# A change to a kernel

A Trainium2 kernel in raw Bass. Each change is traced through the code before it is run; then its result is given, and at the end why.

## The inputs

From the reference program:

~~~python
D_MODEL = 1024
BATCH = 1
SEQ = 1024
DEPTH = 1
DEC_BATCH = 8
DEC_SEQ = 8
PAST_LEN = 256
PAGE_SIZE = 128
HEAD_DIM = 64
N_HEADS = D_MODEL // HEAD_DIM
H_A = (3 * N_HEADS) // 8
G_B = N_HEADS // 4
H_C = N_HEADS - H_A - G_B
W_A = H_A * HEAD_DIM
W_B = G_B * HEAD_DIM
W_C = H_C * HEAD_DIM
MIX_WIDTH = W_A + W_B + W_C
GDN_CONV = 4
GDN_CHUNK = 64
CHUNK = 128
FOX_QBLOCK = 128
D_FF = 2816
FFN_CONV = 3
N_IN = 4 * W_A + 2 * H_A + 2 * W_B + 3 * W_C + H_C
EPS = 1e-6
NEG_INF = -1e30
kernel_name = 'hymba_gdn_gmlp_fox_convffn_step'
~~~

The reference program's inputs, by name, type and shape:

~~~text
x_prompt: float32 [1, 1024, 1024]
x_sample: float32 [8, 8, 1024]
state_gdn_conv: float32 [1, 8, 3, 1152]
state_gdn_S: float32 [1, 8, 6, 64, 64]
cache_fox_k: float32 [1, 20, 128, 6, 64]
cache_fox_v: float32 [1, 20, 128, 6, 64]
cache_fox_logf: float32 [1, 20, 128, 6]
state_ffn_conv: float32 [1, 8, 2, 5632]
page_table: int32 [8, 2]
c_prompt: float32 [1, 1024]
c_sample: float32 [8, 1024]
w_ada: float32 [1, 1024, 6144]
b_ada: float32 [1, 6144]
g_pre_mix: float32 [1, 1024]
g_post_mix: float32 [1, 1024]
g_pre_ffn: float32 [1, 1024]
g_post_ffn: float32 [1, 1024]
w_in: float32 [1, 1024, 3218]
w_out: float32 [1, 1024, 1024]
gdn_conv_w: float32 [1, 4, 1152]
gdn_A_log: float32 [1, 6]
gdn_dt_bias: float32 [1, 6]
gdn_norm_g: float32 [1, 64]
chunk_ln_g: float32 [1, 256]
chunk_ln_b: float32 [1, 256]
chunk_w_s: float32 [1, 4, 128, 128]
chunk_b_s: float32 [1, 4, 128]
fox_f_bias: float32 [1, 6]
w_up: float32 [1, 1024, 5632]
ffn_conv_w: float32 [1, 3, 5632]
w_down: float32 [1, 2816, 1024]
~~~

## The kernel

This version passes the check below. Parts that the changes do not touch are left out, as marked.

~~~python
from contextlib import ExitStack
import concourse.bass as bass
import numpy as np
from concourse import mybir
F32 = mybir.dt.float32
BF16 = mybir.dt.bfloat16
F32R = mybir.dt.float32r
I32 = mybir.dt.int32
ACT = mybir.ActivationFunctionType
ALU = mybir.AluOpType
AX = mybir.AxisListType
P = 128
D = 1024
KD = D // P
SEQ = 1024
NT = SEQ // P
NBATCH = 8
SSEQ = 8
NSAMP = NBATCH * SSEQ
TOK = SEQ + NSAMP
# ... lines 21 to 29 left out
KF = D_FF // P
# ... lines 31 to 43 left out
C_ID = 0
# ... lines 45 to 123 left out
    def __init__(self, eng, sem, base=0):
        self.eng, self.sem, self.base, self.n = eng, sem, base, 0
    def link(self, ins, K=None):
# ... lines 127 to 135 left out
    for sem, n in waits:
# ... lines 137 to 146 left out
    def sem(name, ahead=0):
        taken.append(nc.alloc_semaphore(name=name))
        if ahead:
            nc.sync.sem_inc(taken[-1], ahead)
        return taken[-1]
    return sem
def flat(ap):
    return ap.rearrange("p a n -> p (a n)")
class Kernel:
    pass
def modulation(nc, ctx, K):
    with ExitStack() as own:
        sem = stage_semaphores(nc, own)
        sb = lambda n, s, d=F32: own.enter_context(nc.sbuf_tensor(n, s, d))
# ... lines 161 to 167 left out
        ps = [own.enter_context(nc.psum_tensor(f"mod_ps{i}", [P, 512], F32)) for i in range(2)]
# ... lines 169 to 227 left out
        def _(act):
            act.wait_ge(c_in, 16)
            act.activation(csT[:], cT[:], ACT.Silu).then_inc(c_silu, 1)
            def evict(g, k, first):
# ... lines 232 to 235 left out
                act.activation(mr[:, k], ps[k][0:NSEQ, :], ACT.Copy).then_inc(mod_out, 1)
# ... lines 237 to 242 left out
        def _(dve):
# ... lines 244 to 249 left out
            for n, (shift, scale) in enumerate(((0, 1), (3, 4))):
                dve.scalar_tensor_tensor(
                    K.gain[:, n], modT[:, scale * KD:(scale + 1) * KD, :], 1.0,
                    K.gpre[:, n, :].unsqueeze(2).broadcast_to([P, KD, NSEQ]), ALU.add, ALU.mult).then_inc(g_done, 1)
# ... lines 254 to 273 left out
def token_projection(nc, ctx, K):
    with ExitStack() as own:
        sem = stage_semaphores(nc, own)
        sb = lambda n, s, d=F32: own.enter_context(nc.sbuf_tensor(n, s, d))
        xt = K.xt
        junk = sb("tp_junk", [P, D])
        hs = sb("tp_hs", [P, 2, KD, P])
        uv = sb("tp_uv", [P, 2, 2 * W_B])
        ss = sb("tp_ss", [P, 2, 4])
# ... lines 283 to 297 left out
        x_in = K.x_in
        small_in = sem("tp_small_in")
        sumsq, ms_set, r_set, xn_set, x_turned = sem("sumsq"), sem("ms_set"), sem("r_set"), sem("xn_set"), sem("x_turned")
# ... lines 301 to 305 left out
        half_set, ws_set, v_out, cv_out = sem("half_set"), sem("ws_set"), sem("v_out"), sem("cv_out")
# ... lines 307 to 311 left out
        def _(sp):
            def load(t, k, rows=P):
                sp.dma_start(xt[0:rows, k], K.x[bass.ds(t * P, rows)]).then_inc(x_in[k], 16)
# ... lines 315 to 318 left out
            def step(t, k, rows, nxt):
# ... lines 320 to 327 left out
                sp.dma_start(K.scr_tok[bass.ds(t * P, rows)], tok[0:rows, k]).then_inc(tok_out[k], 16)
# ... lines 329 to 353 left out
        def _(pool):
            pool.memset(mhalf[:], -0.5).then_inc(half_set, 1)
            pool.wait_ge(half_set, 1)
# ... lines 357 to 362 left out
            def stage(t, k, rows):
                wait_apart(pool, K, (sumsq, t + 1))
                pool.tensor_scalar(ss[0:rows, k, 1:2], ss[0:rows, k, 0:1], 1.0 / D, EPS, ALU.mult, ALU.add).then_inc(ms_set, 1)
                pool.wait_ge(ms_set, t + 1)
                pool.tensor_tensor(ss[0:rows, k, 2:3], ss[0:rows, k, 1:2], mhalf[0:rows], ALU.pow).then_inc(r_set, 1)
            def copy_h(t, k, rows):
                pool.wait_ge(h_set, t + 1)
                pool.tensor_copy(K.hT[:, :, bass.ds(t * P, rows)], hs[:, k, :, 0:rows]).then_inc(h_copied, 1)
            def step(t, k, rows, nxt):
# ... lines 372 to 376 left out
                pool.tensor_scalar(mv[0:rows, 2:3], mv[0:rows, 1:2], EPS, None, ALU.add).then_inc(ln_v, 1)
# ... lines 378 to 382 left out
        def _(act):
            def stage(t, k, rows):
                act.wait_ge(x_in[k], 8 * (t - k) + 16)
                act.activation(junk[0:rows], xt[0:rows, k], ACT.Square, accum_out=ss[0:rows, k, 0:1]).then_inc(sumsq, 1)
                act.wait_ge(r_set, t + 1)
                act.activation(xt[0:rows, k], xt[0:rows, k], ACT.Copy, scale=ss[0:rows, k, 2:3]).then_inc(xn_set, 1)
            def step(t, k, rows, nxt):
# ... lines 390 to 399 left out
                act.activation(v_of(t, rows), psV[0:rows, 0:W_C].rearrange("p (j b d) -> p j b d", j=PAIRS, b=2),
                               ACT.Copy).then_inc(vc_set, 1)
            tiles(act, stage, step)
        @block.vector
        def _(dve):
# ... lines 405 to 419 left out
            def step(t, k, rows, nxt):
# ... lines 421 to 436 left out
                dve.tensor_tensor(v, v, lnb[0:rows], ALU.add).then_inc(vln_set, 1)
# ... lines 438 to 445 left out
        def _(pe):
# ... lines 447 to 453 left out
            def gemm(t, ps, k, rows, part, sem_):
# ... lines 455 to 481 left out
def feature_projection(nc, ctx, K):
    with ExitStack() as own:
        sem = stage_semaphores(nc, own)
        sb = lambda n, s, d=F32: own.enter_context(nc.sbuf_tensor(n, s, d))
        RING = 4
# ... lines 487 to 503 left out
        ps = [own.enter_context(nc.psum_tensor(f"fp_ps{i}", [P, 3, 512], F32)) for i in range(2)]
# ... lines 505 to 512 left out
        sq_set, n_mm, r_set = sem("fp_sq_set"), sem("fp_n_mm"), sem("fp_r_set")
# ... lines 514 to 522 left out
        def _(sp):
# ... lines 524 to 528 left out
            for i in range(FT):
# ... lines 530 to 538 left out
                if 0 <= a < FT_A:
                    sp.wait_ge(silu_set, a + 1)
                    sp.dma_start(K.scr_qkv[:, a], yb[:, a % 3]).then_inc(q_out[a % 3], 16)
                    if a < NQK:
                        sp.wait_ge(r_set, 3 * a + 3)
# ... lines 544 to 557 left out
        def _(pe):
            def norm(a, p):
                c, w = PIECES[p]
                if p < 2:
                    pe.wait_ge(sq_set, a + 1)
                    after(pe, r_set, 3 * a)
                else:
                    pe.wait_ge(r_set, 3 * a + 1)
# ... lines 566 to 572 left out
            for i in range(FT):
# ... lines 574 to 576 left out
                for kk in range(KD):
# ... lines 578 to 587 left out
                    if 0 <= t <= NT and kk == 1:
                        if t == 0:
                            pe.wait_ge(row_dve, 10)
                            pe.wait_ge(row_in, 32)
                            pe.wait_ge(r_set, 3 * NQK)
# ... lines 593 to 619 left out
        def _(act):
            act.wait_ge(zero_set, 3)
            def evict(i):
# ... lines 623 to 627 left out
                act.activation(zs[:, k, :, TAPS_A - 1:], ps[1 - k][:, 2, 0:NSAMP].rearrange("p (b s) -> p b s", s=SSEQ),
                               ACT.Copy).then_inc(fm_out, 1)
            def silu(i):
                act.wait_ge(conv_set, i + 1)
                act.activation(yb[:, i % 3], yb[:, i % 3], ACT.Silu).then_inc(silu_set, 1)
                if i < NQK:
                    act.wait_ge(silu_set, i + 1)
                    after(act, n_mm, 3 * (i - 1))
                    act.activation(sq[:, i % 2], yb[:, i % 3], ACT.Square).then_inc(sq_set, 1)
# ... lines 637 to 655 left out
            for c in range(FT_C):
# ... lines 657 to 664 left out
                act.activation(K.qkc[:, c, SEQ:TOK], ps[i % 2][:, 2, 0:NSAMP], ACT.Copy, scale=scale).then_inc(fm_out, 1)
# ... lines 666 to 670 left out
        def _(dve):
# ... lines 672 to 694 left out
            def norm(a):
                after(dve, r_out[a % 2], 16 * (a // 2))
                for p, (c, w) in enumerate(PIECES):
                    dve.wait_ge(n_mm, 3 * a + p + 1)
                    dve.tensor_scalar(rb[:, a % 2, c:c + w], N_BANK[p][0:2, 0:w], EPS, float(HD) if a < PAIRS else 1.0, ALU.add, ALU.mult)\
                        .then_inc(r_set, 1)
# ... lines 701 to 729 left out
def forgetting_attention(nc, ctx, K):
    with ExitStack() as own:
        sem = stage_semaphores(nc, own)
        sb = lambda n, s, d=F32: own.enter_context(nc.sbuf_tensor(n, s, d))
# ... lines 734 to 744 left out
        c16_set, s_mm, at_chain, max_set, p_set, t_mm, pt_act, pt_dve, pv_mm, dg_set, o_act, o_dve = (
            sem("fa_" + n) for n in "c16_set s_mm at_chain max_set p_set t_mm pt_act pt_dve pv_mm dg_set o_act o_dve".split())
# ... lines 747 to 763 left out
        def spread(eng, n):
# ... lines 765 to 772 left out
            else:
                eng.activation(dst, src, ACT.Copy).then_inc(pt_act, 1)
        def output(eng, q, hh):
# ... lines 776 to 780 left out
            else:
                eng.activation(dst, src, ACT.Copy).then_inc(o_act, 1)
# ... lines 783 to 840 left out
        def _(act):
            def exp(u, hh):
# ... lines 843 to 845 left out
                act.activation(p, p, ACT.Exp, bias=st[:, u % 2, hh, 1:2], accum_out=st[:, u % 2, hh, 2:3]).then_inc(p_set, 1)
# ... lines 847 to 858 left out
        def _(dve):
            dve.tensor_copy(c16[:], K.cst[:, C_ID:C_ID + 2 * P]).then_inc(c16_set, 1)
# ... lines 861 to 875 left out
            def scale(u, hh):
                dve.wait_ge(p_set, 2 * u + hh + 1)
                chain.link(dve.reciprocal(st[:, u % 2, hh, 3:4], st[:, u % 2, hh, 2:3]))
                dve.tensor_scalar(dg[:, u % 2, hh, :], K.ident, st[:, u % 2, hh, 3:4], None, ALU.mult).then_inc(dg_set, 1)
# ... lines 880 to 891 left out
def cached_attention(nc, ctx, K):
    with ExitStack() as own:
        sem = stage_semaphores(nc, own)
        sb = lambda n, s, d=F32: own.enter_context(nc.sbuf_tensor(n, s, d))
# ... lines 896 to 915 left out
        clear, clear_d, q_set, d_set, ca_exp, ca_norm, ca_chain = (
            sem("ca_" + n) for n in "clear clear_d q_set d_set exp norm chain".split())
        ca_s, ca_p, ca_t, ca_pt, ca_v, ca_om, ca_o, ca_out = (
            sem("ca_" + n, 1) for n in "s p t pt v om o out".split())
        block = own.enter_context(nc.Block())
        @block.sync
        def _(sp):
            sp.dma_start(table[:], K.page_table).then_inc(table_in, 16)
            sp.wait_ge(table_in, 16)
            def load(b, k):
                after(sp, ca_v, b)
                for pg in range(NPAGE):
                    v = sp.value_load(table[0:1, bass.ds(b * NPAGE + pg, 1)], min_val=0, max_val=NPOOL - 1)
                    rows = slice(pg * PAGE, (pg + 1) * PAGE)
                    sp.dma_start(kp[:, k, :, rows], K.ckT[bass.ds(v, 1)].rearrange("a p j n -> (a p) j n")).then_inc(page_in[k], 16)
                    sp.dma_start(vp[:, k, pg, :], K.cv[bass.ds(v, 1)].rearrange("a p n -> (a p) n")).then_inc(page_in[k], 16)
                    sp.dma_start(lf[:, k, rows], K.clf[bass.ds(v, 1)].rearrange("a p n -> (a p) n")).then_inc(page_in[k], 16)
# ... lines 933 to 939 left out
        def _(pool):
# ... lines 941 to 943 left out
            def stage(b, k):
# ... lines 945 to 954 left out
                pool.tensor_copy(mk[:, k, PAST:KEYS], K.cst[0:R, bass.ds(b * NSAMP + C_CAUS, NSAMP)]).then_inc(q_set, 1)
# ... lines 956 to 1000 left out
        def _(act):
            with act.Fori(0, NBATCH // 2) as i:
                for k in range(2):
                    b = 2 * i + k
                    act.wait_ge(ca_p, b + 2)
                    act.activation(pb[:, k], pb[:, k], ACT.Exp, bias=st[:, k, 1:2], accum_out=st[:, k, 2:3]).then_inc(ca_exp, 1)
                for k in range(2):
# ... lines 1008 to 1011 left out
                    act.activation(pt[0:NSAMP, k, NPAGE, :], psT[k][0:NSAMP, NPAGE * R:3 * R], ACT.Copy).then_inc(ca_pt, 1)
# ... lines 1013 to 1047 left out
def delta_rule(nc, ctx, K):
    with ExitStack() as own:
        sem = stage_semaphores(nc, own)
        sb = lambda n, s, d=F32: own.enter_context(nc.sbuf_tensor(n, s, d))
# ... lines 1052 to 1081 left out
        ss = sb("dr_ss", [P, 3, H])
# ... lines 1083 to 1089 left out
        Q = {(0, 0): bank[0], (1, 0): bank[1], (0, 1): bank[2], (1, 1): bank[3]}
        bank_k, bank_v = bank[4], bank[5]
        A, B = bank[0:2], bank[2:4]
        C = bank[4:8]
        (dc_in, s0_in, init, m16_set, kv_mm, kv_out, e_mm, e_set, g_mm, la_set, sub_chain, sub_set, bt_init) = (
            sem("dr_" + n) for n in "dc_in s0_in init m16_set kv_mm kv_out e_mm e_set g_mm la_set sub_chain sub_set bt_init".split())
        (ex_set, ex0_set, x_mm, x_set, y_mm, t_set, tt_set, tt6_set, kq_mm, r_set, r_chain, oq_set, vn_mm, vn_set, s_mm, o_mm,
         s2_set, s_set, osb_set, sq_set, red_set, rn_chain, rn_set, oo_set, og_set, ot_mm, h_set) = (
            sem("dr_" + n) for n in ("ex_set ex0_set x_mm x_set y_mm t_set tt_set tt6_set kq_mm r_set r_chain oq_set vn_mm vn_set s_mm "
                                     "o_mm s2_set s_set osb_set sq_set red_set rn_chain rn_set oo_set og_set ot_mm h_set").split())
        sk_mm, sk_set, pick_set, st_mm, s0_scaled, s0_set, s_out = (
            sem("dr_" + n) for n in "sk_mm sk_set pick_set st_mm s0_scaled s0_set s_out".split())
        g_in, la_out, la_in = ([sem(f"dr_{n}{k}") for k in range(3)] for n in ("g_in", "la_out", "la_in"))
# ... lines 1103 to 1128 left out
        def _(sp):
            sp.dma_start(dc[:], K.dcst_d).then_inc(dc_in, 16)
            def load(i):
                n, c0 = SIZE[i], START[i]
                after(sp, g_mm, 4 * (i - 2))
                sp.dma_start(stg[:, i % 3, :, 0:n], K.scr_qkv[:, :, c0:c0 + n]).then_inc(g_in[i % 3], 16)
# ... lines 1135 to 1161 left out
            def again(i):
# ... lines 1163 to 1170 left out
                sp.dma_start(stg[:, i % 3, 0:2 * PAIRS, 0:n], K.scr_qkv[:, 0:2 * PAIRS, c0:c0 + n]).then_inc(g_in[i % 3], 16)
# ... lines 1172 to 1215 left out
        def _(pool):
# ... lines 1217 to 1247 left out
            def norm(i):
                n = SIZE[i]
                pool.wait_ge(red_set, i + 1)
                pool.tensor_scalar(ss[0:n, 1], ss[0:n, 0], 1.0 / HD, EPS, ALU.mult, ALU.add).then_inc(rn_chain, 1)
                pool.wait_ge(rn_chain, i + 1)
                pool.tensor_tensor(ss[0:n, 2], ss[0:n, 1], mhalf[0:n], ALU.pow).then_inc(rn_set, 1)
            def gate(i):
# ... lines 1255 to 1257 left out
                pool.tensor_tensor(flat(oo[0:n]), flat(oo[0:n]), tok[0:n, i % 2, 0:W_A], ALU.mult).then_inc(og_set, 1)
# ... lines 1259 to 1283 left out
        def _(pe):
            def turn_kv(i):
                n = SIZE[i]
                pe.wait_ge(g_in[i % 3], 16 * (i // 3 + 1))
# ... lines 1288 to 1292 left out
            def decays(i):
                n, c0 = SIZE[i], START[i]
                mask = mk16 if n == P else mk8
                for b, (e, x, nh) in enumerate(BANK):
                    after(pe, la_set, 4 * (i - 1) + b + 1)
                    ps = Q[e, x]
# ... lines 1299 to 1368 left out
            def state_products(i):
                n = SIZE[i]
                pe.wait_ge(g_in[i % 3], 16 * ((NP + i) // 3 + 1))
# ... lines 1372 to 1382 left out
            def new_values(i):
                n = SIZE[i]
                ps = C[2] if i else C[3]
                pe.wait_ge(r_set, i + 1)
# ... lines 1387 to 1396 left out
            def outputs(i):
                n = SIZE[i]
                ps = C[2] if i else C[3]
# ... lines 1400 to 1422 left out
            def sample_states():
                pe.wait_ge(s0_in, 16)
                pe.wait_ge(kv_out, 2 * NP)
                pe.wait_ge(g_in[0], 16 * 4)
# ... lines 1427 to 1488 left out
        def _(act):
# ... lines 1490 to 1520 left out
            def values(i):
# ... lines 1522 to 1526 left out
                act.activation(flat(vn[0:n]), (C[2] if i else C[3])[0:n, 0:W_A], ACT.Copy).then_inc(vn_set, 1)
            def square(i):
# ... lines 1529 to 1531 left out
                act.activation(sq[0:n], osb[0:n], ACT.Square).then_inc(sq_set, 1)
            def mixed(i):
                n, c0 = SIZE[i], START[i]
                act.wait_ge(ot_mm, i + 1)
                act.activation(K.hT[:, 0:3, c0:c0 + n], C[0][:, 0:3 * n].rearrange("p (j c) -> p j c", j=3), ACT.Copy).then_inc(h_set, 1)
                act.activation(K.hT[:, 3:5, c0:c0 + n], C[1][:, 0:2 * n].rearrange("p (j c) -> p j c", j=2), ACT.Copy).then_inc(h_set, 1)
# ... lines 1538 to 1569 left out
        def _(dve):
# ... lines 1571 to 1589 left out
            def t_of(i, l, g):
# ... lines 1591 to 1593 left out
                dve.tensor_tensor(T[:, i % 2, g::2], T[:, i % 2, g::2], a, ALU.subtract).then_inc(t_set, 1)
                dve.wait_ge(y_mm, 10 * p + 4 * l + 2 * g + 2)
                dve.tensor_tensor(TT[:, i % 2, g::2], TT[:, i % 2, g::2], b, ALU.subtract).then_inc(tt_set, 1)
            def residual(i):
# ... lines 1598 to 1600 left out
                if i:
                    for e in range(2):
                        ps = C[e][:, 0:192].rearrange("p (h d) -> p h d", h=G3)
# ... lines 1604 to 1608 left out
                dve.tensor_tensor(R[0:n], bv[0:n, i], R1[0:n], ALU.subtract).then_inc(r_set, 1)
                if i:
                    for e in range(2):
                        ps = C[e][:, 192:384].rearrange("p (h d) -> p h d", h=G3)
# ... lines 1613 to 1616 left out
            def scaled(i):
# ... lines 1618 to 1620 left out
                dve.tensor_tensor(oo[0:n], osb[0:n], by_head(ss[0:n, 2], n), ALU.mult).then_inc(oo_set, 1)
            def out(i):
# ... lines 1623 to 1627 left out
                dve.tensor_tensor(flat(osb[0:n]), flat(oq[0:n]), (C[2] if i else C[3])[0:n, 0:W_A], ALU.add).then_inc(osb_set, 1)
            def state(i):
                dve.wait_ge(s_mm, i)
                dve.wait_ge(s2_set, i)
                dve.tensor_tensor(S[:], S2[:], C[3][:, 0:PAIRS * HD].rearrange("p (j v) -> p j v", j=PAIRS), ALU.add).then_inc(s_set, 1)
            def sums(i):
                n = SIZE[i]
                dve.wait_ge(sq_set, i + 1)
                after(dve, rn_set, i)
                dve.tensor_reduce(ss[0:n, 0], sq[0:n], AX.X, ALU.add).then_inc(red_set, 1)
# ... lines 1638 to 1650 left out
            for j in range(PAIRS):
                dve.wait_ge(st_mm, 2 * j + 2)
                dve.wait_ge(s0_scaled, j + 1)
                dve.tensor_tensor(S0[:, j], S0[:, j], C[j][:].rearrange("p (b v) -> p b v", b=NBATCH), ALU.add).then_inc(s0_set, 1)
# ... lines 1655 to 1670 left out
def output_projection(nc, ctx, K):
    with ExitStack() as own:
        sem = stage_semaphores(nc, own)
        sb = lambda n, s, d=F32: own.enter_context(nc.sbuf_tensor(n, s, d))
# ... lines 1675 to 1678 left out
        x1 = sb("op_x1", [P, 2, D])
        xn = sb("op_xn", [P, 2, D])
        junk = sb("op_junk", [P, D])
        ss = sb("op_ss", [P, 2, 8])
        mhalf = sb("op_mhalf", [P, 1])
        gg = sb("op_gg", [P, 2, D])
# ... lines 1685 to 1688 left out
        (g_in, staged, mm, sq_set, r_chain, r_set, x1_chain, x1_set, sq1_set, r1_set, xn_set, turned, h2_set, h2_chain,
         gg_set, half_set, hi_set, lo_set) = (sem("op_" + n) for n in (
             "g_in staged mm sq_set r_chain r_set x1_chain x1_set sq1_set r1_set xn_set turned h2_set h2_chain gg_set "
             "half_set hi_set lo_set").split())
        x_in = [sem("op_x_in0"), sem("op_x_in1")]
# ... lines 1694 to 1704 left out
        def _(sp):
            for kk in range(KD):
                sp.dma_start(wo[:, kk], K.w_out_d[:, kk]).then_inc(w_in[kk], 16)
            sp.dma_start(gp[:], K.gpost_d[0:1].broadcast_to([P, D])).then_inc(g_in, 16)
            sp.dma_start(gg[:, 0], K.scr[0:1, 2 * D:3 * D].broadcast_to([P, D])).then_inc(g_in, 16)
            for b in range(NBATCH):
                sp.dma_start(gg[b * SSEQ:(b + 1) * SSEQ, 1], K.scr[b + 1:b + 2, 2 * D:3 * D].broadcast_to([SSEQ, D]))\
                    .then_inc(g_in, 16)
            def step(t, k, rows):
                after(sp, x1_set, t - 1)
                sp.dma_start(xt[0:rows, k], K.x[bass.ds(t * P, rows)]).then_inc(x_in[k], 16)
            tiles(sp, step)
        @block.gpsimd
        def _(pool):
            pool.memset(mhalf[:], -0.5).then_inc(half_set, 1)
            pool.wait_ge(half_set, 1)
            def stage(t, k, rows):
                after(pool, mm, t - 1)
                pool.tensor_copy(ms[:, k, :, 0:rows], K.hT[:, :, bass.ds(t * P, rows)]).then_inc(staged, 1)
            def step(t, k, rows):
                for i, (ready, out) in enumerate(((sq_set, r_set), (sq1_set, r1_set))):
                    c = 4 * i
                    wait_apart(pool, K, (ready, t + 1))
                    pool.tensor_scalar(ss[0:rows, k, c + 1:c + 2], ss[0:rows, k, c:c + 1], 1.0 / D, EPS, ALU.mult, ALU.add)\
                        .then_inc(r_chain, 1)
                    pool.wait_ge(r_chain, 2 * t + i + 1)
                    pool.tensor_tensor(ss[0:rows, k, c + 2:c + 3], ss[0:rows, k, c + 1:c + 2], mhalf[0:rows], ALU.pow)\
                        .then_inc(out, 1)
            def lo(t, rows):
                pool.wait_ge(hi_set, t + 1)
                pool.tensor_tensor(K.h_lo[:, :, bass.ds(t * P, rows)], h_of[rows][:, :, 0:rows],
                                   K.h_hi[:, :, bass.ds(t * P, rows)], ALU.subtract).then_inc(lo_set, 1)
# ... lines 1737 to 1757 left out
        def _(pe):
            def gemm(t, k, rows):
# ... lines 1760 to 1767 left out
                last.then_inc(mm, 1)
# ... lines 1769 to 1785 left out
        def _(act):
            def step(t, k, rows):
                act.wait_ge(mm, t + 1)
                act.activation(junk[0:rows], psO[k][0:rows, :], ACT.Square, accum_out=ss[0:rows, k, 0:1]).then_inc(sq_set, 1)
                act.wait_ge(x1_set, t + 1)
                act.activation(junk[0:rows], x1[0:rows, k], ACT.Square, accum_out=ss[0:rows, k, 4:5]).then_inc(sq1_set, 1)
                act.dma_start(K.scr_x[bass.ds(t * P, rows)], x1[0:rows, k]).then_inc(x1_out[k], 16)
                act.wait_ge(r1_set, t + 1)
                after(act, turned, t - 1)
                act.activation(xn[0:rows, k], x1[0:rows, k], ACT.Copy, scale=ss[0:rows, k, 6:7]).then_inc(xn_set, 1)
            def hi(t, rows):
                act.wait_ge(h2_set, t + 1)
                act.activation(K.h_hi[:, :, bass.ds(t * P, rows)], h_of[rows][:, :, 0:rows], ACT.Copy).then_inc(hi_set, 1)
# ... lines 1799 to 1811 left out
        def _(dve):
            dve.wait_ge(g_in, 16 * (2 + NBATCH))
            dve.tensor_tensor(gg[:, 0], gg[:, 0], gp[:], ALU.mult)
            dve.tensor_tensor(gg[0:NSAMP, 1], gg[0:NSAMP, 1], gp[0:NSAMP], ALU.mult).then_inc(gg_set, 1)
            dve.wait_ge(gg_set, 1)
            def residual(t, k, rows):
                dve.wait_ge(r_set, t + 1)
# ... lines 1819 to 1825 left out
                dve.wait_ge(x_in[k], 8 * (t - k) + 16)
                dve.tensor_tensor(x1[0:rows, k], x1[0:rows, k], xt[0:rows, k], ALU.add).then_inc(x1_set, 1)
# ... lines 1828 to 1851 left out
def ffn_up(nc, ctx, K, yT):
    with ExitStack() as own:
        sem = stage_semaphores(nc, own)
        sb = lambda n, s, d=F32: own.enter_context(nc.sbuf_tensor(n, s, d))
        RING = 2
        NTILE = 2 * KF
        wu = sb("fu_w", [P, RING, KD, P])
        w_hi = sb("fu_whi", [P, RING, KD, P], F32R)
        w_lo = sb("fu_wlo", [P, RING, KD, P], F32R)
# ... lines 1861 to 1866 left out
        ps = [own.enter_context(nc.psum_tensor(f"fu_ps{i}", [P, 3, 512], F32)) for i in range(2)]
        w_in = [sem(f"fu_w_in{k}") for k in range(RING)]
        w_hi_set, w_lo_set, small_in, mm, out, halo, chain_s, gelu_set, y_set, zero_set, st_out = (sem("fu_" + n) for n in (
# ... lines 1870 to 1879 left out
        def _(sp):
# ... lines 1881 to 1884 left out
            with sp.Fori(1, NTILE // RING) as i:
                for k in range(RING):
                    sp.wait_ge(w_lo_set, RING * (i - 1) + k + 1)
                    sp.dma_start(wu[:, k], K.w_up_d[bass.ds(RING * i + k, 1)].rearrange("a p k n -> (a p) k n"))\
# ... lines 1889 to 1894 left out
        def _(pe):
            def tile(i, slot):
                pe.wait_ge(w_hi_set, i + 1)
                after(pe, out, i - 1)
                for kk in range(KD):
                    for h in (K.h_hi, K.h_lo):
                        for n, (c, size) in enumerate(COLS):
                            pe.matmul(ps[slot][:, n, 0:size], w_hi[:, slot, kk, :], h[:, kk, c:c + size],
                                      start=(kk == 0 and h is K.h_hi), stop=False)
                pe.wait_ge(w_lo_set, i + 1)
                for kk in range(KD):
                    for n, (c, size) in enumerate(COLS):
                        last = pe.matmul(ps[slot][:, n, 0:size], w_lo[:, slot, kk, :], K.h_hi[:, kk, c:c + size],
                                         start=False, stop=(kk == KD - 1))
                last.then_inc(mm, 1)
            pairs(pe, tile)
        @block.gpsimd
        def _(pool):
            for k in range(2):
                pool.memset(zp[:, k, 0:TAPS_F - 1], 0.0).then_inc(zero_set, 1)
            def split(i, k):
                pool.wait_ge(w_hi_set, i + 1)
                after(pool, mm, i - 1)
                pool.tensor_tensor(w_lo[:, k], wu[:, k], w_hi[:, k], ALU.subtract).then_inc(w_lo_set, 1)
            def tile(i, k):
                after(pool, conv_set, i)
                pool.tensor_copy(zs[:, k, :, 0:TAPS_F - 1], prev[:, bass.ds(i, 1)].rearrange("p a b n -> p (a b) n"))\
# ... lines 1922 to 1924 left out
                pool.tensor_copy(flat(pst[:, bass.ds(i, 1)]), zp[:, k, SEQ:SEQ + TAPS_F - 1]).then_inc(copied, 1)
                pool.tensor_copy(prev[:, bass.ds(i, 1)].rearrange("p a b n -> p (a b) n"), zs[:, k, :, SSEQ:])\
                    .then_inc(copied, 1)
            split(0, 0)
            split(1, 1)
            pool.wait_ge(small_in, 32)
            tile(0, 0)
            with pool.Fori(1, KF) as i:
                split(2 * i, 0)
                tile(2 * i - 1, 1)
                split(2 * i + 1, 1)
# ... lines 1936 to 1938 left out
        def _(act):
            act.wait_ge(zero_set, 2)
            def split(i, k):
                act.wait_ge(w_in[k], 8 * (i - k) + 16)
                after(act, mm, i - 1)
                act.activation(w_hi[:, k], wu[:, k], ACT.Copy).then_inc(w_hi_set, 1)
            def evict(i, k):
                act.wait_ge(mm, i + 1)
                after(act, conv_set, i)
                after(act, copied, 2 * i - 1)
                act.activation(zp[:, k, TAPS_F - 1:TAPS_F - 1 + 2 * THIRD].rearrange("p (a n) -> p a n", a=2),
                               ps[k][:, 0:2, 0:THIRD], ACT.Copy)
                act.activation(zp[:, k, TAPS_F - 1 + 2 * THIRD:], ps[k][:, 2, 0:REST], ACT.Copy)
                act.activation(zs[:, k, :, TAPS_F - 1:], ps[k][:, 2, REST:REST + NSAMP].rearrange("p (b s) -> p b s", s=SSEQ),
                               ACT.Copy).then_inc(out, 1)
            def gelu(j):
                act.wait_ge(conv_set, 2 * j + 2)
                act.activation(flat(yT[:, bass.ds(j, 1)]), flat(yT[:, bass.ds(j, 1)]), ACT.Gelu_apprx_tanh).then_inc(gelu_set, 1)
            split(0, 0)
            split(1, 1)
            evict(0, 0)
            with act.Fori(1, KF) as j:
                split(2 * j, 0)
                evict(2 * j - 1, 1)
                gelu(j - 1)
                split(2 * j + 1, 1)
# ... lines 1965 to 1968 left out
        def _(dve):
            dve.wait_ge(small_in, 32)
            def conv(j, k):
                i = 2 * j + k
                chain = Chain(dve, chain_s, i * 4)
                y = yT[:, bass.ds(j, 1)] if k == 0 else cb[:].unsqueeze(1)
                yp = flat(y[:, :, 0:SEQ])
                ys = y[:, :, SEQ:TOK].rearrange("p a (b s) -> p (a b) s", s=SSEQ)
                dve.wait_ge(out, i + 1)
                dve.wait_ge(halo, i + 1)
                for tap in range(TAPS_F):
                    w = flat(cw[:, bass.ds(i, 1), tap:tap + 1])
                    a, b = zp[:, k, tap:tap + SEQ], zs[:, k, :, tap:tap + SSEQ]
                    if tap == 0:
                        one = dve.tensor_scalar(yp, a, w, None, ALU.mult)
                        two = dve.tensor_scalar(ys, b, w, None, ALU.mult)
                    else:
                        one = dve.scalar_tensor_tensor(yp, a, w, yp, ALU.mult, ALU.add)
                        two = dve.scalar_tensor_tensor(ys, b, w, ys, ALU.mult, ALU.add)
                    if tap < TAPS_F - 1:
                        one.then_inc(chain_s, 1)
                        chain.n += 1
                        chain.link(two)
                two.then_inc(conv_set, 1)
            def pair(j):
                conv(j, 0)
                conv(j, 1)
                dve.wait_ge(conv_set, 2 * j + 3)
                dve.wait_ge(gelu_set, j + 1)
                y = flat(yT[:, bass.ds(j, 1)])
                dve.tensor_tensor(y, y, cb[:], ALU.mult).then_inc(y_set, 1)
            pair(0)
            with dve.Fori(1, KF) as j:
                pair(j)
def ffn_down(nc, ctx, K, yT):
    with ExitStack() as own:
        sem = stage_semaphores(nc, own)
        sb = lambda n, s, d=F32: own.enter_context(nc.sbuf_tensor(n, s, d))
        RING = 2
        NPASS, TP = 3, 3
        W = TP * P
        wd = sb("fd_w", [P, RING, D])
        w_hi = sb("fd_whi", [P, RING, D], F32R)
        w_lo = sb("fd_wlo", [P, RING, D], F32R)
        y_hi = sb("fd_yhi", [P, RING, W], F32R)
        y_lo = sb("fd_ylo", [P, RING, W], F32R)
        x1 = sb("fd_x1", [P, TP, D])
        yo = sb("fd_yo", [P, TP, D])
        junk = sb("fd_junk", [P, D])
        ss = sb("fd_ss", [P, TP, 4])
# ... lines 2019 to 2033 stand in the diff
                after(sp, lo_set, g - RING + 1)
# ... lines 2035 to 2040 stand in the diff
                sp.dma_start(gg[b * SSEQ:(b + 1) * SSEQ, 1], K.scr[b + 1:b + 2, 5 * D:6 * D].broadcast_to([SSEQ, D]))\
                    .then_inc(g_in, 16)
            for p in range(NPASS):
                with sp.Fori(1, KF // 2) as i:
                    for k in range(2):
                        load(2 * i + k, k, 2 * i + k + KF * p)
                if p + 1 < NPASS:
                    for k in range(2):
                        load(k, k, k + KF * (p + 1))
# ... lines 2050 to 2056 stand in the diff
                part(1, 1, 1 + KF * p, p)
                if late and p:
                    late(p - 1)
                with eng.Fori(1, KF // 2) as i:
                    for k in range(2):
                        part(2 * i + k, k, 2 * i + k + KF * p, p)
                if p + 1 < NPASS:
                    part(0, 0, KF * (p + 1), p + 1)
                for n, rows in enumerate(width(p)[1]):
                    finish(p, n, rows)
            if late:
                late(NPASS - 1)
        @block.gpsimd
        def _(pool):
# ... lines 2071 to 2079 stand in the diff
                pool.tensor_scalar(ss[0:rows, k, 1:2], ss[0:rows, k, 0:1], 1.0 / D, EPS, ALU.mult, ALU.add)\
                    .then_inc(r_chain, 1)
                pool.wait_ge(r_chain, t + 1)
                pool.tensor_tensor(ss[0:rows, k, 2:3], ss[0:rows, k, 1:2], mhalf[0:rows], ALU.pow).then_inc(r_set, 1)
# ... lines 2084 to 2098 stand in the diff
            for p in range(NPASS):
                slice_of(p, 0, KF * p, first=True)
                slice_of(p, 1, KF * p + 1)
                with pe.Fori(1, KF // 2 - 1) as i:
                    for k in range(2):
                        slice_of(p, k, 2 * i + k + KF * p)
# ... lines 2105 to 2113 stand in the diff
                act.wait_ge(w_in[k], 8 * (g - k) + 16)
                after(act, mm, g - 1)
# ... lines 2116 to 2128 stand in the diff
                    store(act, TP * p + n)
            slices(act, part, finish, late)
            for n in range(TP):
                act.wait_ge(y_out[n], 16 * NPASS)
# ... lines 2133 to 2142 stand in the diff
                t = TP * p + n
                if t == 0:
                    dve.wait_ge(g_in, 16 * (2 + NBATCH))
                    dve.tensor_tensor(gg[:, 0], gg[:, 0], gp[:], ALU.mult)
                    dve.tensor_tensor(gg[0:NSAMP, 1], gg[0:NSAMP, 1], gp[0:NSAMP], ALU.mult).then_inc(gg_set, 1)
# ... lines 2148 to 2154 stand in the diff
                dve.wait_ge(x_in, 16 * TP * (p + 1))
                for n, rows in enumerate(width(p)[1]):
                    dve.tensor_tensor(yo[0:rows, n], yo[0:rows, n], x1[0:rows, n], ALU.add).then_inc(out_set, 1)
            slices(dve, part, finish, late)
def build(nc, A, O):
    K = Kernel()
    with ExitStack() as ctx:
        sb = lambda stack, n, s, d=F32, side="left": stack.enter_context(nc.sbuf_tensor(n, s, d, side=side))
        sem = lambda n: ctx.enter_context(nc.semaphore(n))
        K.x, K.cT, K.w_ada, K.b_ada, K.cst_d, K.gpre_d = A["x"], A["cT"], A["w_ada"], A["b_ada"], A["cst"], A["gpre"]
        K.dcst_d = A["dcst"]
        K.w_tm_d, K.gn_d, K.lng_d, K.lnb_d, K.wsT_d, K.wsT8_d, K.bs_d = (A[n] for n in "w_tm gn lng lnb wsT wsT8 bs".split())
        K.w_fm_d, K.gprev_d, K.gconv_d, K.bias_d, K.reset_d = (A[n] for n in "w_fm gprev gconv bias reset".split())
        K.page_table, K.ckT, K.cv, K.clf, K.s0_d = (A[n] for n in "page_table ckT cv clf s0".split())
        K.w_out_d, K.gpost_d, K.w_up_d, K.fprev_d, K.fconv_d, K.w_down_d = (
            A[n] for n in "w_out gpost w_up fprev fconv w_down".split())
        K.y, K.v_out, K.chunk_v, K.p_gconv, K.s_gconv, K.k_out, K.logf_out, K.p_S, K.s_S, K.p_fconv, K.s_fconv = (
            O[n] for n in "y v chunk_v p_gconv s_gconv k logf p_S s_S p_fconv s_fconv".split())
        K.scr = nc.dram_tensor("scr_mod", (NSEQ, 6 * D), F32).ap()
        K.scr_x = nc.dram_tensor("scr_x1", (TOK, D), F32).ap()
        K.scr_tok = nc.dram_tensor("scr_tok", (TOK, W_A + W_B), F32).ap()
        K.scr_qkv = nc.dram_tensor("scr_qkv", (P, FT_A, TOK), F32).ap()
        scr_la = nc.dram_tensor("scr_la", (NT + 1, 2, H_A * (P * P + P)), F32).ap()
        K.la_at = lambda i, n, a: head_squares(scr_la[i, a], n)
        K.la_blocks = lambda i, n: diagonal_blocks(scr_la[i, 1], n)
        K.scr_T = nc.dram_tensor("scr_T", (2, NT + 1, 8 * H_A, 256), F32).ap()
        K.scr_nd = nc.dram_tensor("scr_nd", (H_C, SEQ), F32).ap()
        K.cst_in, K.x_in, K.w_tm_in = sem("cst_in"), [sem("x_in0"), sem("x_in1")], [sem(f"w_tm_in{k}") for k in range(3)]
        K.scr_out = [sem("scr_out0"), sem("scr_out1")]
        with ExitStack() as mixer, ExitStack() as up:
            K.cst = sb(mixer, "cst", [P, C_END], side="right")
            K.gpre = sb(mixer, "gpre", [P, 2, KD], side="right")
            K.gain = sb(mixer, "gain", [P, 2, KD, NSEQ], side="right")
            K.shift = sb(mixer, "shift", [P, 2, KD, NSEQ], side="right")
            K.hT = sb(mixer, "hT", [P, KD, TOK], side="right")
            K.ident, K.tri = K.cst[:, C_ID:C_ID + P], K.cst[:, C_TRI:C_TRI + P]
            K.tri8 = K.cst[0:NSAMP, C_TRI8:C_TRI8 + NSAMP]
            with ExitStack() as mix:
                K.rows = sb(mix, "rows", [P, TOK])
                K.tm = sb(mix, "tm", [P, NT + 1, 5 * H_A])
                K.ec = sb(mix, "ec", [P, NT + 1, 3 * H_A])
                K.gl = sb(mix, "gl", [P, PAIRS, 16])
                with ExitStack() as group_c:
# ... lines 2198 to 2204 left out
                    K.qkc = sb(group_c, "qkc", [P, FT_C, TOK])
# ... lines 2206 to 2210 left out
            K.h_hi, K.h_lo = (sb(up, n, [P, KD, TOK], F32R) for n in ("h_hi", "h_lo"))
            output_projection(nc, ctx, K)
            mixer.close()
            with ExitStack() as ffn:
                yT = sb(ffn, "yT", [P, KF, TOK], side="right")
                ffn_up(nc, ctx, K, yT)
                up.close()
                ffn_down(nc, ctx, K, yT)
# ... lines 2219 to 2223 left out
    rows = ap[0:H_A * (n // 16) * step].rearrange("(q x) -> q x", x=step)[:, 0:16 * n]
    return rows.rearrange("q (r y) -> q r y", r=16)[:, :, 0:16]
OUTS = {
    "y": (TOK, D), "v": (TOK, W_C), "chunk_v": (NSAMP, W_B), "p_gconv": (P, FT_A, TAPS_A - 1),
    "s_gconv": (P, FT_A, NBATCH, TAPS_A - 1), "k": (P, PAIRS, TOK), "logf": (H_C, TOK), "p_S": (P, PAIRS, HD),
    "s_S": (P, PAIRS, NBATCH, HD), "p_fconv": (P, 2 * KF, TAPS_F - 1), "s_fconv": (P, 2 * KF, NBATCH, TAPS_F - 1),
}
def kernel(**inputs):
# ... lines 2232 to 2250 left out
    before = lambda s: np.ascontiguousarray(s.reshape(*s.shape[:2], -1, P).transpose(3, 2, 0, 1))
    arrays = {
# ... lines 2253 to 2257 left out
        "gpre": np.stack([part(a["g_pre_mix"][0]), part(a["g_pre_ffn"][0])], 1),
# ... lines 2259 to 2286 left out
    rows = lambda v: v.transpose(2, 1, 0).reshape(1, 1, v.shape[2], -1)
    srows = lambda v: v.transpose(2, 3, 1, 0).reshape(1, NBATCH, v.shape[3], -1)
    back = lambda v: v.reshape(*v.shape[:-1], KF, 2, P).swapaxes(-3, -2).reshape(v.shape)
    k = r["k"].transpose(2, 1, 0).reshape(TOK, H_C, HD)
# ... lines 2291 to 2303 left out
~~~

## The check

Each version is built for the chip and then run in the instruction-level simulator with its race detector on. The run must end, and the outputs must be finite and agree with the reference within bounds. A version can fail by a data race, a semaphore race, a deadlock, NaN or inf, wrong values, a read of memory that it has not written, or a refusal by the build. The simulator fills memory that was never written with NaN and refuses most reads of bytes that still belong to an earlier tile.

## Change 1, to the kernel above

~~~diff
--- before.py
+++ after.py
@@ -2019,15 +2019,21 @@
         mhalf = sb("fd_mhalf", [P, 1])
         gg = sb("fd_gg", [P, 2, D])
         gp = sb("fd_gp", [P, D])
+        both = sb("fd_both", [P, D])
+        stack = sb("fd_stack", [P, NSAMP])
+        ps_s = own.enter_context(nc.psum_tensor("fd_ps_s", [P, D], F32))
         ps = [own.enter_context(nc.psum_tensor(f"fd_ps{i}", [P, D], F32)) for i in range(TP)]
         w_in = [sem(f"fd_w_in{k}") for k in range(RING)]
-        (g_in, x_in, w_hi_set, y_hi_set, lo_set, mm, acc, sq_set, r_chain, r_set, out_chain, out_set, gg_set, half_set) = (
-            sem("fd_" + n) for n in "g_in x_in w_hi_set y_hi_set lo_set mm acc sq_set r_chain r_set out_chain out_set gg_set half_set".split())
+        (g_in, x_in, w_hi_set, y_hi_set, lo_set, mm, acc, sq_set, r_chain, r_set, out_chain, out_set, gg_set, half_set,
+         both_set, stack_set, fold_mm) = (
+            sem("fd_" + n) for n in "g_in x_in w_hi_set y_hi_set lo_set mm acc sq_set r_chain r_set out_chain out_set gg_set half_set both_set stack_set fold_mm".split())
         y_out = [sem(f"fd_y_out{n}") for n in range(TP)]
         block = own.enter_context(nc.Block())
         def width(p):
-            sizes = [P if TP * p + n < NT else NSAMP for n in range(TP)]
+            sizes = [NSAMP if TP * p + n == 0 else P for n in range(TP)]
             return sum(sizes), sizes
+        def first_token(t):
+            return (t - 1) * P if t else SEQ
         @block.sync
         def _(sp):
             def load(f, k, g):
@@ -2035,6 +2041,8 @@
                 sp.dma_start(wd[:, k], K.w_down_d[bass.ds(f, 1)].rearrange("a p n -> (a p) n")).then_inc(w_in[k], 16)
             load(0, 0, 0)
             load(1, 1, 1)
+            for h in (slice(0, NSAMP), slice(NSAMP, P)):
+                sp.dma_start(stack[h], K.cst_d[h, C_ID + h.start:C_ID + h.stop]).then_inc(stack_set, 16)
             sp.dma_start(gp[:], K.gpost_d[1:2].broadcast_to([P, D])).then_inc(g_in, 16)
             sp.dma_start(gg[:, 0], K.scr[0:1, 5 * D:6 * D].broadcast_to([P, D])).then_inc(g_in, 16)
             for b in range(NBATCH):
@@ -2050,7 +2058,7 @@
                 for n, rows in enumerate(width(p)[1]):
                     t = TP * p + n
                     after(sp, out_set, t - TP + 1)
-                    sp.dma_start(x1[0:rows, n], K.scr_x[t * P:t * P + rows]).then_inc(x_in, 16)
+                    sp.dma_start(x1[0:rows, n], K.scr_x[first_token(t):first_token(t) + rows]).then_inc(x_in, 16)
         def slices(eng, part, finish, late=None):
             part(0, 0, 0, 0)
             for p in range(NPASS):
@@ -2071,9 +2079,13 @@
             pool.memset(mhalf[:], -0.5).then_inc(half_set, 1)
             pool.wait_ge(half_set, 1)
             def part(f, k, g, p):
-                w = width(p)[0]
                 after(pool, mm, g - 1)
-                pool.tensor_copy(y_hi[:, k, 0:w], flat(yT[:, bass.ds(f, 1), p * W:p * W + w])).then_inc(y_hi_set, 1)
+                if p == 0:
+                    pool.tensor_copy(y_hi[:, k, 0:NSAMP], flat(yT[:, bass.ds(f, 1), SEQ:TOK]))
+                    pool.tensor_copy(y_hi[:, k, P:W], flat(yT[:, bass.ds(f, 1), 0:W - P])).then_inc(y_hi_set, 1)
+                else:
+                    c = first_token(TP * p)
+                    pool.tensor_copy(y_hi[:, k], flat(yT[:, bass.ds(f, 1), c:c + W])).then_inc(y_hi_set, 1)
             def finish(p, n, rows):
                 t, k = TP * p + n, n
                 pool.wait_ge(sq_set, t + 1)
@@ -2084,15 +2096,25 @@
             slices(pool, part, finish)
         @block.tensor
         def _(pe):
+            def fold():
+                pe.wait_ge(stack_set, 32)
+                for c in range(0, D, 512):
+                    last = pe.matmul(ps_s[0:NSAMP, c:c + 512], stack[:], both[:, c:c + 512], start=True, stop=True)
+                last.then_inc(fold_mm, 1)
             def slice_of(p, k, g, first=False, end=False):
                 pe.wait_ge(lo_set, g + 1)
                 for n in range(TP):
-                    if first and p:
+                    if first and p == 1 and n == 0:
+                        pe.wait_ge(both_set, 1)
+                    elif first and p:
+                        if p == 1 and n == 1:
+                            fold()
                         pe.wait_ge(out_chain, TP * (p - 1) + n + 1)
-                    for m, (w, y) in enumerate(((w_hi, y_hi), (w_hi, y_lo), (w_lo, y_hi))):
+                    products = ((w_hi, y_hi), (w_lo, y_hi)) if p == 0 and n == 0 else ((w_hi, y_hi), (w_hi, y_lo), (w_lo, y_hi))
+                    for m, (w, y) in enumerate(products):
                         for c in range(0, D, 512):
                             last = pe.matmul(ps[n][:, c:c + 512], y[:, k, n * P:(n + 1) * P], w[:, k, c:c + 512],
-                                             start=(first and m == 0), stop=(end and m == 2))
+                                             start=(first and m == 0), stop=(end and m == len(products) - 1))
                     if end and n < TP - 1:
                         last.then_inc(acc, 1)
                 last.then_inc(mm, 1)
@@ -2105,9 +2127,9 @@
                 slice_of(p, 0, KF * p + KF - 2)
                 slice_of(p, 1, KF * p + KF - 1, end=True)
         def store(act, t):
-            rows = P if t < NT else NSAMP
+            rows = P if t else NSAMP
             act.wait_ge(out_set, t + 1)
-            act.dma_start(K.y[t * P:t * P + rows], yo[0:rows, t % TP]).then_inc(y_out[t % TP], 16)
+            act.dma_start(K.y[first_token(t):first_token(t) + rows], yo[0:rows, t % TP]).then_inc(y_out[t % TP], 16)
         @block.scalar
         def _(act):
             def part(f, k, g, p):
@@ -2116,13 +2138,17 @@
                 act.activation(w_hi[:, k], wd[:, k], ACT.Copy).then_inc(w_hi_set, 1)
             def finish(p, n, rows):
                 t = TP * p + n
-                if n < TP - 1:
+                if t == 0:
+                    act.wait_ge(acc, 1)
+                    act.activation(both[:], ps[0][:], ACT.Copy).then_inc(both_set, 1)
+                    act.wait_ge(fold_mm, 1)
+                elif n < TP - 1:
                     act.wait_ge(acc, (TP - 1) * p + n + 1)
                 else:
                     act.wait_ge(mm, KF * (p + 1))
                 after(act, sq_set, t)
                 after(act, out_chain, t - TP + 1)
-                act.activation(junk[0:rows], ps[n][0:rows, :], ACT.Square, accum_out=ss[0:rows, n, 0:1])\
+                act.activation(junk[0:rows], (ps[n] if t else ps_s)[0:rows, :], ACT.Square, accum_out=ss[0:rows, n, 0:1])\
                     .then_inc(sq_set, 1)
             def late(p):
                 for n in range(TP):
@@ -2133,10 +2159,14 @@
         @block.vector
         def _(dve):
             def part(f, k, g, p):
-                w = width(p)[0]
                 dve.wait_ge(y_hi_set, g + 1)
                 after(dve, mm, g - 1)
-                dve.tensor_tensor(y_lo[:, k, 0:w], flat(yT[:, bass.ds(f, 1), p * W:p * W + w]), y_hi[:, k, 0:w], ALU.subtract)
+                if p == 0:
+                    dve.tensor_tensor(y_hi[:, k, NSAMP:P], flat(yT[:, bass.ds(f, 1), SEQ:TOK]), y_hi[:, k, 0:NSAMP], ALU.subtract)
+                    dve.tensor_tensor(y_lo[:, k, P:W], flat(yT[:, bass.ds(f, 1), 0:W - P]), y_hi[:, k, P:W], ALU.subtract)
+                else:
+                    c = first_token(TP * p)
+                    dve.tensor_tensor(y_lo[:, k], flat(yT[:, bass.ds(f, 1), c:c + W]), y_hi[:, k], ALU.subtract)
                 dve.wait_ge(w_hi_set, g + 1)
                 dve.tensor_tensor(w_lo[:, k], wd[:, k], w_hi[:, k], ALU.subtract).then_inc(lo_set, 1)
             def finish(p, n, rows):
@@ -2148,7 +2178,7 @@
                     dve.wait_ge(gg_set, 1)
                 dve.wait_ge(r_set, t + 1)
                 after(dve, y_out[n], 16 * p)
-                dve.scalar_tensor_tensor(yo[0:rows, n], ps[n][0:rows, :], ss[0:rows, n, 2:3], gg[0:rows, 0 if t < NT else 1],
+                dve.scalar_tensor_tensor(yo[0:rows, n], (ps[n] if t else ps_s)[0:rows, :], ss[0:rows, n, 2:3], gg[0:rows, 0 if t else 1],
                                          ALU.mult, ALU.mult).then_inc(out_chain, 1)
             def late(p):
                 dve.wait_ge(out_chain, TP * (p + 1))
~~~

### Trace

1. The hunks in order.
 - Allocations: SBUF `both` [128,1024] and `stack` [128,64], PSUM `ps_s` [128,1024], semaphores `both_set`, `stack_set`, `fold_mm`.
 - `width` and `first_token`: tile t=0 is now the 64 sample tokens, t=1..8 the sequence tiles.
 - SP: two DMAs into `stack`, and x1 loads through `first_token`.
 - Pool `part`: `y_hi` filled by two copies in pass 0.
 - PE: new `fold`, a changed first wait in pass 1, two products for tile 0.
 - Store: rows and address.
 - ACT `finish`: copy to `both`, wait on `fold_mm`, Square from `ps_s`.
 - DVE `part`: low half of samples into `y_hi[64:128]`. DVE `finish`: source and gain index.

2. Space. PSUM: `ps_s` is 4 KiB per partition, two banks; the three `ps` take six. Together that is 8 banks, 16 KiB, exactly the PSUM the Trainium skill gives under its PSUM page. `ffn_up` owned its banks in its own stack, closed by then. SBUF: yT 95744, three weight rings 24576, y rings 6144, x1 and yo 24576, junk 4096, small 52, gg 8192, gp 4096, both 4096, stack 256: 171828 bytes, and `up.close()` and `mixer.close()` have run. It fits with tens of KiB to spare.

3. Token mapping. t=0 gives 1024, t=1 gives 0, t=8 gives 896. Pass 0 `y_hi[:, k, P:W]` takes yT 0:256 (256 columns each side). Pass 1: c = `first_token(3)` = 256, to 640. Pass 2: c = 640, to 1024. Every column is covered once. x1 reads scr_x at 1024:1088 for t=0, where output projection wrote its t=8 with 64 rows. The store uses the same map. Row counts are [64,128,128], then all 128. Gain `0 if t else 1` gives the sample gains, `gg[0:64, 1]`, to t=0 alone.

4. The packed tile. Columns 0:64 hold hi, 64:128 hold lo. With `y` as the stationary operand, ps[0] rows 0:64 become hi·(w_hi+w_lo) and rows 64:128 lo·(w_hi+w_lo). Is `y_lo[:, k, 0:P]`, unwritten in pass 0, ever read then? The `products` tuple for `p == 0 and n == 0` has no `y_lo`; n=1 and n=2 read columns 128:384, which DVE writes. In pass 1 DVE writes all of `y_lo[:, k]` before `lo_set`. No stale read arises.

5. Start and stop. Tile 0 in pass 0: start at g=0, m=0; stop at g=21, m=1, because `len(products) - 1` is 1. The halves c=0 and c=512 lie in separate banks, so neither start clears the other's bits. `last.then_inc(acc, 1)` fires for n=0 with the final matmul of the two-product list.

6. Pool to DVE. The first copy into `y_hi[:, k, 0:NSAMP]` carries no increment; only the second has `y_hi_set`. Can DVE read the first copy early? The GPSIMD page says each Q7 is strict FIFO and an instruction completes only when all eight cores have their writes drained. Each core reaches copy two only after its share of copy one, and copy two reads nothing copy one wrote. The count therefore covers both. DVE then writes columns 64:128, disjoint from both pool copies.

7. DVE to PE. DVE issues the two subtracts, waits `w_hi_set`, and issues the `w_lo` subtract with `lo_set`. The engine is an in-order queue, and neither subtract reads the other's output: the second reads `y_hi[P:W]`, written by Pool. PE waits `lo_set` g+1. Reuse of a slot: DVE has `after(dve, mm, g - 1)`; at g=2 that is mm 1, the matmuls of g=0. At g=22 Pool overwrites slot 0 after mm 21, which implies g=20's DVE write was consumed. Closed in both directions. An F32R destination for a DVE write is what `y_lo` already was, and both sides are 64 columns.

8. The fold operands. `stack[0:64]` gets cst rows 0:64, columns C_ID+0:64; `stack[64:128]` gets rows 64:128, columns C_ID+64:128. C_ID is the column of `K.ident`, so each half is a 64×64 identity. stack.T @ both sums rows r and r+64, output [64,512] per bank, fp32 on both sides. Is `stack` complete? Two DMAs of 16, and `pe.wait_ge(stack_set, 32)` needs the whole total, so partial counts cannot satisfy it. The contraction uses 128 rows of `both`, all written, since ps[0] was accumulated on all 128.

9. Deadlock at the pass border. ACT `finish(0,0)` waits acc 1, copies, then waits `fold_mm` 1. The fold sits in PE slice g=22 at n=1, behind `lo_set` 23. That needs DVE `part(0, 0, 22, 1)`, which needs Pool's and ACT's parts for g=22; `slices` calls each before `finish`. Those parts wait mm 21, already reachable. The SP load for g=22 waits lo_set 21 and comes before the x1 loads. So PE passes lo_set 23, then `both_set` 1, satisfied by ACT's copy after acc 1, runs n=0, then folds.

10. After the fold, PE waits out_chain 2. ACT squares ps_s, Pool makes r_set 1, DVE reads ps_s for out_chain 1; ACT takes acc 2, then DVE gives 2. n=2 waits 3, for which ACT needs mm 22, incremented at the end of g=21 before all this. The fold standing ahead of the out_chain wait is what avoids a circle. Pass 2, n=0 takes the ordinary branch, out_chain 4.

11. PSUM conflicts. PE restarts ps[0] in pass 1 after only `both_set` 1. Does another engine still read ps[0] for t=0? ACT's Square and DVE's multiply both select `ps_s` when t is 0, so the copy was the sole reader. On ps_s, ACT starts after fold_mm, DVE after r_set 1, hence after sq_set 1. PE never writes it again. Later waits on ps[1] and ps[2] keep their counts: out_chain 2 and 3.

12. Remaining buffers. `both` is written once and read once. `ss` slot 0 at t=3: ACT has out_chain 1. `junk` is guarded by `after(act, sq_set, t)`. x1 slot 0 in pass 1 waits out_set 1, and `late(0)` runs in pass 1 after part g=23, needing out_chain 3 from `finish`. That chain terminates. yo rows 64:128 of slot 0 are unread until pass 1 writes them.

13. Weighing. No place remained open. The riskiest new access is PE overwriting ps[0] in pass 1 ahead of out_chain, closed by `pe.wait_ge(both_set, 1)` together with `(ps[n] if t else ps_s)` in both readers. Next is Pool's unsignalled first copy, closed by completion order per core. The values should match, with one extra lo·lo term that only adds accuracy. The forecast is a pass.

Verdict before the run: it passes the check (chance of passing: 90 in 100).

### Result

The version passed the check. It also gave the right result on a Trainium2 chip.

## Why change 1 passed

A near version read memory that it had not written, or went out of bounds:

~~~text
RuntimeError: Attempt to read data for sbuf tensor cst (id: 6) accessed memory that's potentially conflicting with
  - yT (line 2191, 
~~~

From that version to this one:

~~~diff
--- before.py
+++ after.py
@@ -2042,4 +2042,6 @@
             load(0, 0, 0)
             load(1, 1, 1)
+            for h in (slice(0, NSAMP), slice(NSAMP, P)):
+                sp.dma_start(stack[h], K.cst_d[h, C_ID + h.start:C_ID + h.stop]).then_inc(stack_set, 16)
             sp.dma_start(gp[:], K.gpost_d[1:2].broadcast_to([P, D])).then_inc(g_in, 16)
             sp.dma_start(gg[:, 0], K.scr[0:1, 5 * D:6 * D].broadcast_to([P, D])).then_inc(g_in, 16)
@@ -2096,5 +2098,5 @@
         def _(pe):
             def fold():
-                pe.wait_ge(stack_set, 1)
+                pe.wait_ge(stack_set, 32)
                 for c in range(0, D, 512):
                     last = pe.matmul(ps_s[0:NSAMP, c:c + 512], stack[:], both[:, c:c + 512], start=True, stop=True)
@@ -2184,5 +2186,4 @@
                 for n, rows in enumerate(width(p)[1]):
                     dve.tensor_tensor(yo[0:rows, n], yo[0:rows, n], x1[0:rows, n], ALU.add).then_inc(out_set, 1)
-            dve.tensor_tensor(stack[:], K.ident[:, 0:NSAMP], K.ident[:, NSAMP:P], ALU.add).then_inc(stack_set, 1)
             slices(dve, part, finish, late)
 def build(nc, A, O):
~~~

The operand easiest to get wrong is `stack`, the pair of 64×64 identities that folds the hi and lo rows. It is built inside `ffn_down`, after `mixer.close()` has ended the life of `K.cst`, and `K.ident` is only a view of `K.cst`. `yT` is then allocated with `side="right"`, the side that held `cst`.

The near version computed `stack` on DVE from `K.ident[:, 0:NSAMP]` and `K.ident[:, NSAMP:P]`. The message names a read of `cst` potentially conflicting with `yT`, which fits that line: the name survives in Python but the bytes belong to `yT`. The deciding rule, that the simulator refuses most reads of bytes that belong to another tensor, comes from the check and the message.

This version reads the DRAM source: `sp.dma_start(stack[h], K.cst_d[h, C_ID + h.start:C_ID + h.stop])`. DRAM outlives the SBUF stacks. The two DMAs fill rows 0:64 and 64:128, and `pe.wait_ge(stack_set, 32)` takes both full increments of 16 before `fold` reads.

The early restart of `ps[0]` also holds: after `both_set` 1, Square and the DVE multiply take `ps_s` for t=0.

The trace in hindsight. The forecast was right. Step 8 decided the operand: it traced `stack` to two DMAs and the total of 32. It took the source as `cst` and never asked which copy was still alive, although step 2 had noted that `mixer.close()` had run; the near version's danger was therefore met but not named.

Step 6 is false in its source: "The GPSIMD page says each Q7 is strict FIFO". That wording stands on the TensorE page; the GPSIMD page gives the per-core progress and the completion on drained writes. The conclusion is unaffected.

The space total of 171828 bytes, the eight banks, and the counts mm 21, `lo_set` 23 and `out_chain` 4 recount correctly. The simulator and chip results settle the operands and the values; which schedules could occur beyond those runs is not run.

To carry over. When a change reads a constant in a later stage, check that the SBUF tensor behind the name is still allocated there, since a view such as `K.ident` outlives its stack in Python; a wait on the full count of its DMAs covers a fresh load from DRAM.
